# A change to a kernel

A Trainium2 kernel in raw Bass. Each change is traced through the code before it is run; then its result is given, and at the end why.

## The inputs

From the reference program:

~~~python
D_MODEL = 1024
BATCH = 1
SEQ = 512
DEPTH = 2
SSM_WIDTH = D_MODEL // 2
SSM_GROUP = 16
SSM_GROUPS = SSM_WIDTH // SSM_GROUP
SSM_STATE = 64
POOL_WIDTH = D_MODEL // 2
POOL_WINDOWS = (2, 4, 8, 16)
POOL_GROUP = POOL_WIDTH // len(POOL_WINDOWS)
HEAD_DIM = 64
N_HEADS = (D_MODEL // 2) // HEAD_DIM
N_KV_HEADS = 2
GQA_GROUP = N_HEADS // N_KV_HEADS
ATTN_WIDTH = N_HEADS * HEAD_DIM
KV_WIDTH = N_KV_HEADS * HEAD_DIM
BRANCH_WIDTH = D_MODEL // 2
N_BRANCH = 3
CMP_BLOCK = 32
CMP_STRIDE = 16
CMP_HIDDEN = 256
SEL_BLOCK = 64
SEL_TOP = 16
WINDOW = 512
Q_BLOCK = 64
ROPE_THETA = 10000.0
FF_HIDDEN = -(-8 * D_MODEL // (3 * 256)) * 256
DEEPNORM_ALPHA = (2 * DEPTH) ** 0.25
DEEPNORM_BETA = (8 * DEPTH) ** -0.25
LN_EPS = 1e-5
NEG = -1e30
IN_SIZES = (SSM_WIDTH, POOL_WIDTH, ATTN_WIDTH) + (KV_WIDTH,) * 6 + (3 * N_HEADS, N_BRANCH * D_MODEL)
IN_WIDTH = sum(IN_SIZES)
IN_OFFSETS = tuple(sum(IN_SIZES[:i + 1]) for i in range(len(IN_SIZES) - 1))
~~~

The reference program's inputs, by name, type and shape:

~~~text
x: float32 [1, 512, 1024]
positions: int32 [1, 512]
w_in: float32 [2, 1024, 5400]
ssm_a_re: float32 [2, 32, 64]
ssm_a_im: float32 [2, 32, 64]
ssm_log_dt: float32 [2, 32]
ssm_b_re: float32 [2, 32, 64, 16]
ssm_b_im: float32 [2, 32, 64, 16]
ssm_c_re: float32 [2, 32, 16, 64]
ssm_c_im: float32 [2, 32, 16, 64]
ssm_d: float32 [2, 512]
ssm_w_glu: float32 [2, 512, 1024]
pool_w: float32 [2, 4, 128, 128]
pool_scale: float32 [2, 512]
cmp_pos: float32 [2, 2, 32, 64]
cmp_w1: float32 [2, 2, 2048, 256]
cmp_b1: float32 [2, 2, 256]
cmp_w2: float32 [2, 2, 256, 64]
w_branch: float32 [2, 3, 512, 1024]
w_out: float32 [2, 1024, 1024]
ln_g: float32 [2, 2, 1024]
ln_b: float32 [2, 2, 1024]
ffn_w_in: float32 [2, 1024, 5632]
ffn_w_out: float32 [2, 2816, 1024]
~~~

## The kernel

This version passes the check below. Parts that the changes do not touch are left out, as marked.

~~~python
import math
from contextlib import ExitStack
import numpy as np
import concourse.bass as bass
from concourse import mybir
D, S, L, P = 1024, 512, 2, 128
KD = D // P
FF = 2816
KF = FF // P
HD, CH, NCMP, CSTR = 64, 256, 31, 16
NP = 32
SG, SC, SN = 32, 16, 64
TAP, NCH = 8, S // 8
GP = SG // 2
# ... lines 15 to 17 left out
SCALE = HD ** -0.5
# ... lines 19 to 24 left out
NA1, NA2, NB1, NB2, NGL, NC, NO, NF, NG = 6, 4, 2, 4, 4, 10, KD, 2 * KF, KF
# ... lines 26 to 35 left out
NSLAB = OG + NG
ACT_OUTS = OGL
DGL, DC, DF = 0, 8, 40
DVE_OUTS = DF + NF
# ... lines 40 to 47 stand in the diff
CN = {}
_at = 0
for _n, _w in (("ident", P), ("rot", P), ("dmask", P), ("cadd", 4 * NP), ("c01", 4 * NP), ("icnt", 64), ("inv", 1), ("sum4", 24), ("sgn", 1)):
    CN[_n] = (_at, _at + _w)
    _at += _w
NCN = _at
def build_program(nc, wstream, w1s, smalls, norms, consts, xin, pos, out):
# ... lines 55 to 59 left out
    ADD, SUB, MUL, MAX, MIN = ALU.add, ALU.subtract, ALU.mult, ALU.max, ALU.min
    scr_u = nc.dram_tensor("scratch_u", (4, SC, 8, TAP, NCH), f32).ap()
    scr_x = nc.dram_tensor("scratch_x", (P, 4, D), f32).ap()
    scr_k = nc.dram_tensor("scratch_k", (4, SC, 8, 2 * P), f32).ap()
    base = -(-nc.sbuf_base // 32) * 32
    used = {}
    def place(name, at, shape, dt=f32):
        n = 1
        for d in shape[1:]:
            n *= d
        used[name] = (at, at + n)
        return nc.alloc_sbuf_tensor_at(name, shape, dt, offset=base + 4 * at)
    top = [0]
    def own(name, shape, dt=f32):
        n = 1
        for d in shape[1:]:
            n *= d
        n = -(-n // 8) * 8
        t = place(name, top[0], shape, dt)
        top[0] += n
        return t
    xf_at = top[0]
    top[0] += KD * S
    xh = own("xh", [P, KD, S], f32r)
    xl = own("xl", [P, KD, S], f32r)
    raw = own("raw", [P, 2, 1024])
    whi = own("whi", [P, 2, 1024], f32r)
    wlo = own("wlo", [P, 2, 1024], f32r)
    big_at = top[0]
    top[0] += 2 * KF * S
    hh = place("hh", big_at, [P, KF, S], f32r)
    hl = place("hl", big_at + KF * S, [P, KF, S], f32r)
    gates = place("gates", big_at, [P, 16, S])
    whi_end = place("whi_end", big_at, [P, 3, 1024], f32r)
    wlo_end = place("wlo_end", big_at + 3072, [P, 3, 1024], f32r)
    xt = place("xt", xf_at, [P, 4, D])
    w1 = place("w1", big_at, [P, 2, 16 * CH])
    nsh = place("nsh", big_at + 8192, [P, 4, S], f32r)
    nsl = place("nsl", big_at + 10240, [P, 4, S], f32r)
    plh = place("plh", xf_at, [P, 4, S], f32r)
    pll = place("pll", xf_at + 2048, [P, 4, S], f32r)
    glh = place("glh", big_at + 16384, [P, 4, S], f32r)
    gll = place("gll", big_at + 18432, [P, 4, S], f32r)
    upool = place("upool", big_at + 20480, [P, 4, S])
    ys_at = top[0]
    ysh = own("ysh", [P, 4, S], f32r)
    ysl = own("ysl", [P, 4, S], f32r)
    mgh = place("mgh", ys_at, [P, KD, S], f32r)
    mgl = place("mgl", big_at + 12288, [P, KD, S], f32r)
    cos_t = own("cos_t", [P, S])
    sin_t = own("sin_t", [P, S])
    kv_at = top[0]
# ... lines 112 to 118 stand in the diff
    vct = own("vct", [2 * NP, P])
    gq = own("gq", [P, 4, 24])
    tiny = own("tiny", [P, 64])
# ... lines 122 to 127 stand in the diff
        nonlocal at
        t = place(name, at, shape)
        at += -(-int(np.prod(shape[1:])) // 8) * 8
        return t
    eph = more("eph", [P, 2, GP, NCH])
    r8m = more("r8m", [P, GP, NCH])
    lam = more("lam", [P, 2, 9, GP])
    php = more("php", [P, 2, 9, GP])
# ... lines 136 to 141 stand in the diff
    tb = more("tb", [P, 576])
    gqt = place("gqt", at, [P, S])
    bch = place("bch", at, [P, 2, GP, SC])
    at += S
    assert at <= big_at + 20480, at - big_at
    at = big_at + 4096
    srot = more("srot", [P, 2, 4, NCH])
    gsc = more("gsc", [P, 2, 4, NCH])
    y8 = more("y8", [P, 4, 8, SC])
    assert at <= big_at + 6144
    yfm = place("yfm", big_at + 6144, [P, 4, S])
    at = xf_at
    vmat = more("vmat", [P, 2, 4, TAP * SC])
    vt = more("vt", [P, 2, 4, P])
    wmat = more("wmat", [P, 2, 4, 9 * SC])
    u8 = more("u8", [P, 8, NCH])
    assert at <= xf_at + 4096
    at = big_at + 8192
    toep_b = more("toep_b", [P, 8, P])
    wmat_b = more("wmat_b", [P, 2, 4, 9 * SC])
    u8_b = more("u8_b", [P, 8, NCH])
    assert at <= big_at + 8192 + 6 * S
    vmat_b = place("vmat_b", big_at + 2048, [P, 2, 4, TAP * SC])
    u8_d = place("u8_d", big_at + 8192 + 6 * S, [P, 8, NCH])
    vmats = (vmat, vmat_b)
    toeps, wmats, u8s = (toep, toep_b), (wmat, wmat_b), (u8, u8_b, u8_c, u8_d)
    ksh = place("ksh", used["toep"][0], [P, 2, S])
    ksh_c = place("ksh_c", big_at + 20480, [P, S])
    ygt = place("ygt", used["toep"][0], [P, S])
    kam = place("kam", ys_at, [SC, 8, P])
    skip = place("skip", ys_at + 1024, [SC, SG, SC])
    at = ys_at
    zpm = more("zpm", [P, 2, 2, S // 2])
    z2 = more("z2", [P, 2, 2, S // 2])
    zb = more("zb", [P, 2, 2, S])
    assert at <= ys_at + 4096
    sct = place("sct", ys_at + 2048, [P, 4, 256])
    hid = place("hid", big_at + 20480 + 1024, [P, 4, 2 * NP])
    hgt = place("hgt", big_at + 20480 + 1280, [P, 4, 2 * NP])
    hidt = place("hidt", big_at + 20480 + 1536, [P, CH])
# ... lines 182 to 189 stand in the diff
    qsh_b = more("qsh_b", [P, S])
    qraw_a = place("qraw_a", big_at + 11776, [P, S])
# ... lines 192 to 204 stand in the diff
    plb = place("plb", xf_at + 2048, [P, 4, S])
    gt = place("gt", kv_at, [P, S])
    gv = place("gv", kv_at + 512, [P, S])
    acc = place("acc", kv_at, [P, 2, S])
    tmp = place("tmp", kv_at + 1024, [P, 2, S])
    tg2 = place("tg2", big_at + 20480, [P, 2, S])
# ... lines 211 to 218 left out
    with ctx:
        ps = ctx.enter_context(nc.psum_tensor("ps", [P, 8, S], f32))
        def sem(name):
            return ctx.enter_context(nc.semaphore(name))
        raw_loaded = [sem("raw_loaded_even"), sem("raw_loaded_odd")]
        hi_ready, lo_ready, slab_done = sem("hi_ready"), sem("lo_ready"), sem("slab_done")
        act_out_freed, dve_out_freed = sem("act_out_freed"), sem("dve_out_freed")
        x_in = [sem("x_in_%d" % g) for g in range(4)]
        x_hi, x_ready = sem("x_hi"), sem("x_ready")
        consts_in, small_head_in, small_in = sem("consts_in"), sem("small_head_in"), sem("small_in")
        w1_in = [sem("w1_keys_in"), sem("w1_values_in")]
        rope_arg, rope_done = sem("rope_arg"), sem("rope_done")
        toep_zero = sem("toep_zero")
        qgate_psum, qgate_copied, qgate_tok, qgate_tanh = (sem(n) for n in ("qgate_psum", "qgate_copied", "qgate_tok", "qgate_tanh"))
        k_shifted, krot_done = [sem("k_rope_shifted"), sem("k_cmp_shifted")], sem("krot_done")
        vtok_psum, vtok_ready = sem("vtok_psum"), sem("vtok_ready")
        z_perm, z_ready = sem("z_perm"), sem("z_ready")
        z2_in = [sem("z2_keys_in"), sem("z2_values_in")]
        hid_tok, hid_copied, hid_psum, hid_biased, hid_ready = (
            sem(n) for n in ("hid_tok", "hid_copied", "hid_psum", "hid_biased", "hid_ready"))
        kc_psum, kc_ready = sem("kc_psum"), sem("kc_ready")
        masks_ready = sem("masks_ready")
        gelu_arg, gelu_tanh = sem("gelu_arg"), sem("gelu_tanh")
        dt_ready, angle_ready, sincos_ready = (sem(n) for n in ("dt_ready", "angle_ready", "sincos_ready"))
        lam_ready, eph_ready = (sem(n) for n in ("lam_ready", "eph_ready"))
        u_stored, u8_in = sem("u_stored"), [sem("u8_in_%d" % j) for j in range(4)]
        mats_even_ready, vt_psum, vt_ready, ka_psum, ka_copied, k_stored, k_zeroed = (
            sem(n) for n in ("mats_even_ready", "vt_psum", "vt_ready", "ka_psum", "ka_copied", "k_stored", "k_zeroed"))
        mats_ready = [mats_even_ready, sem("mats_odd_ready")]
        vmat_ready = sem("vmat_ready")
        toep_in = [sem("toep_in_even"), sem("toep_in_odd")]
# ... lines 250 to 255 stand in the diff
            sem(n) for n in ("s_psum", "s_max", "s_exp", "s_ratio", "p_first", "p_second", "s_tpsum", "pt_first", "pt_second", "o_psum", "o_hi", "o_ready"))
        pool_ready, mix_psum, mix_hi_ready, mix_ready = sem("pool_ready"), sem("mix_psum"), sem("mix_hi_ready"), sem("mix_ready")
        glu_tanh, glu_raw, glu_hi, glu_ready = sem("glu_tanh"), sem("glu_raw"), sem("glu_hi"), sem("glu_ready")
        mg_tanh, mg_raw, mg_hi, mg_ready = sem("mg_tanh"), sem("mg_raw"), sem("mg_hi"), sem("mg_ready")
        t_psum, ln_var, ln_sd, ln_scalars, ln_first, ln_second, xt_psum, ln_x = (
            sem(n) for n in ("t_psum", "ln_var", "ln_sd", "ln_scalars", "ln_first", "ln_second", "xt_psum", "ln_x"))
        ff_tanh, ff_raw, ff_hi, ff_ready = sem("ff_tanh"), sem("ff_raw"), sem("ff_hi"), sem("ff_ready")
        x_stored, x_back = sem("x_stored"), sem("x_back")
        out_done = sem("out_done")
# ... lines 265 to 281 left out
        def sbank(i):
            return 4 if i % 2 == 0 else 0
        def turned_at(i, kv):
            n = P * (i % 8 // 2 + 1)
            return (2, n * kv) if n <= S // 2 else (2 + kv, 0)
# ... lines 287 to 290 left out
        def att_bufs(j):
            return qraws[j % 2], qsh_b if j else qsh_a, pc_b if j else pc_a
        def smv(name, *shape):
            a, b = SM[name]
            v = sm[:, a:b]
# ... lines 296 to 301 left out
        def par_c(name, j):
            return smv(name, GP, SC)[:, 4 * j:4 * j + 4, :]
        def over(tab, q, n, j):
            return tab[:, q, 0:n, 4 * j:4 * j + 4].rearrange("p t g -> p g t").unsqueeze(3).to_broadcast([P, 4, n, SC])
# ... lines 306 to 354 left out
        def _(pool):
            def wait(signal, value):
                pool.drain()
                pool.wait_ge(signal, value)
                pool.tensor_tensor(carry[:, 0:1], carry[:, 1:2], carry[:, 1:2], ADD)
            head = 3 * GP
            def load_head(l):
                pool.dma_start(sm[:, 0:head], smalls[l, :, 0:head]).then_inc(small_head_in, 16)
            def load_small(l):
                pool.dma_start(sm[:, head:NSM], smalls[l, :, head:NSM]).then_inc(small_in, 16)
# ... lines 365 to 368 left out
            wait(x_in[3], 16)
            pool.dma_start(cn[:, :], consts).then_inc(consts_in, 16)
            pool.dma_start(kro[:, 0, :].bitcast(i32), pos.partition_broadcast(P)).then_inc(consts_in, 16)
            pool.dma_start(nrm[:, :, :], norms).then_inc(consts_in, 16)
            load_small(0)
            for j in range(4):
                pool.dma_start(scr_k[j, :, :, 0:P], toep[0:SC, :, :]).then_inc(k_zeroed, 16)
            def tt(o, a, b, op):
                return pool.tensor_tensor(o, a, b, op)
            def cmul(orr, oi, ar, ai, br, bi, t1, t2):
                tt(t1, ar, br, MUL)
                tt(t2, ai, bi, MUL)
                pool.drain()
                tt(orr, t1, t2, SUB)
                pool.drain()
                tt(t1, ar, bi, MUL)
                tt(t2, ai, br, MUL)
                pool.drain()
                return tt(oi, t1, t2, ADD)
            for l in range(L):
                if l:
                    wait(mix_ready, l * 4 + 1)
                    load_head(l)
                    load_small(l)
                wait(sincos_ready, l + 1)
# ... lines 394 to 397 left out
                for w in (1, 2, 4):
                    lo, n = slice(1, w + 1), slice(w + 1, 2 * w + 1)
# ... lines 400 to 407 left out
                while 2 * w < NCH:
# ... lines 409 to 411 left out
                    old, new = slice(0, w), slice(w, 2 * w)
                    cmul(eph[:, 0, :, new], eph[:, 1, :, new], eph[:, 0, :, old], eph[:, 1, :, old],
                         bc(st[:, 12, :], 2, w), bc(st[:, 13, :], 2, w), r8m[:, :, 0:w], r8m[:, :, w:2 * w])
                    pool.drain()
# ... lines 416 to 421 stand in the diff
                    q, q_shift, _ = att_bufs(j)
                    for a in range(0, P, HD):
                        h = HD // 2
                        pool.dma_start(q_shift[a:a + h, :], q[a + h:a + HD, :]).then_inc(q_shifted, 16)
                        pool.dma_start(q_shift[a + h:a + HD, :], q[a:a + h, :]).then_inc(q_shifted, 16)
# ... lines 427 to 429 left out
                for t in range(4):
                    wait(slab_done, l * NSLAB + OC + 15 + t + 3)
                    pool.dma_start(xt[:, t, :], (scr_x if l else xin)[:, t, :]).then_inc(x_back, 16)
        @block.tensor
        def _(pe):
            def products(bank, slot, blocks, hi, lo, first=True, last=True):
                for i, (blk, k) in enumerate(blocks):
                    wh = whi[:, slot, blk * P:blk * P + P]
                    wl = wlo[:, slot, blk * P:blk * P + P]
                    pe.matmul(ps[:, bank, :], wh, hi[:, k, :], start=first and i == 0, stop=False)
                    pe.matmul(ps[:, bank, :], wh, lo[:, k, :], start=False, stop=False)
                    m = pe.matmul(ps[:, bank, :], wl, hi[:, k, :], start=False, stop=last and i == len(blocks) - 1)
                return m
            def x_slab(h, c, bank, freed, o):
                pe.wait_ge(lo_ready, h * 2 + (c + 3))
                pe.wait_ge(freed, o)
                products(bank, c % 2, [(k, k) for k in range(KD)], xh, xl).then_inc(slab_done, 1)
            def x_quarter(n, half, g, x_before):
                cols = slice(2 * P * half, 2 * P * half + 2 * P)
                dst = ps[:, 4 + n % 2, cols]
                pe.wait_ge(x_ready, x_before + 4 * half + g + 1)
                for k in (2 * g, 2 * g + 1):
# ... lines 452 to 457 left out
                    m = pe.matmul(dst, wl, xh[:, k, cols], start=False, stop=k == KD - 1)
                return m
            def residual(n, fh):
                if n % 2 == 0 and fh == 0:
                    pe.wait_ge(x_back, (n // 2 + 1) * 64)
                for t in range(4):
                    for m in range(4):
                        pe.matmul(ps[:, tile_bank(fh, t), P * m:P * m + P], xt[:, t, P * (4 * fh + m):P * (4 * fh + m) + P], ident,
# ... lines 466 to 550 left out
            ident = cnv("ident")
            for l in range(L):
# ... lines 553 to 562 left out
                wg = smv("wg", KD, 32)
# ... lines 564 to 583 left out
                pe.wait_ge(krot_done, l * 3 + 3)
# ... lines 585 to 599 left out
                def s5_kernels(b, j):
                    if j:
                        pe.wait_ge(ka_copied, b)
                    pe.wait_ge(mats_ready[j % 2], l * 2 + (j // 2 + 1))
                    for q in range(2):
                        for g in range(4):
                            for par in range(2):
                                rows = slice(64 * par, 64 * par + 64)
# ... lines 608 to 624 left out
                def s5_outputs(b, j):
# ... lines 626 to 641 left out
                    for gp in range(4):
                        for q in range(2):
                            for par in range(2):
                                rows = slice(64 * par, 64 * par + 64)
# ... lines 646 to 665 left out
                for i in range(2):
                    for j in range(2):
                        rows = slice(64 * j, 64 * j + 2 * NP)
                        m = pe.transpose(ps[:, 6 + j, 2 * NP * i:2 * NP * i + 2 * NP], hidt[rows, P * i:P * i + P], ident[rows, rows])
# ... lines 670 to 676 left out
                w2 = smv("w2", 4, HD)
                for h in range(2):
                    for m2 in range(2):
                        pe.matmul(ps[64 * h:64 * h + 64, 6, 0:NCMP], w2[:, m2, :], hgt[:, m2, NP * h:NP * h + NCMP],
                                  start=m2 == 0, stop=m2 == 1)
                for h in range(2):
                    for m2 in range(2):
                        m = pe.matmul(ps[NP * h:NP * h + NCMP, 7, 0:HD], hgt[:, 2 + m2, NP * h:NP * h + NCMP], w2[:, 2 + m2, :],
                                      start=m2 == 0, stop=m2 == 1)
                m.then_inc(kc_psum, 1)
# ... lines 687 to 703 left out
                def compressed_scores(j, bank):
                    q = att_bufs(j)[0]
                    for t in range(4):
                        m = pe.matmul(ps[:, bank, 2 * NP * t:2 * NP * t + 2 * NP], q[:, P * t:P * t + P], kct[:, :], start=True, stop=True)
                    m.then_inc(cs_psum, 1)
                def compressed_turned(j):
                    pc = att_bufs(j)[2]
                    for t in range(4):
                        m = pe.transpose(ps[0:2 * NP, 3, P * t:P * t + P], pc[:, t, :, :].rearrange("p v n -> p (v n)"), ident)
                    m.then_inc(cs_tpsum, 1)
# ... lines 714 to 725 stand in the diff
                def turned(i):
                    t = i % 8 // 2
                    pe.wait_ge(p_first, l * 32 + (i + 1))
                    pe.wait_ge(p_second, l * 32 + (i + 1))
# ... lines 730 to 736 stand in the diff
                    if i % 8 == 0:
                        pe.wait_ge(o_ready, l * 4 + (j + 1))
                    pe.wait_ge(pt_first, l * 32 + (i + 1))
                    if t > 1:
                        pe.wait_ge(pt_second, l * 16 + (4 * j + (i % 8 - 3)))
                    for k in range(t + 1):
                        for kv in range(2):
                            pe.matmul(ps[64 * kv:64 * kv + 64, 7, P * t:P * t + P], vtok[:, br, k, 64 * kv:64 * kv + 64],
                                      probt[:, i % 2, kv, P * k:P * k + P], start=i % 8 == 0 and k == 0, stop=False)
                    if i % 8 == 3:
                        pe.wait_ge(cs_tready, l * 4 + (j + 1))
                    if br and t:
# ... lines 749 to 753 left out
                def part_slab(n, k0, k1):
                    if k0 == 0:
                        pe.wait_ge(lo_ready, l * NSLAB + (n + 3))
                        pe.wait_ge(act_out_freed, ao + (n + 2))
                    m = products(6, n % 2, [(k, k) for k in range(k0, k1)], xh, xl, k0 == 0, k1 == KD)
                    if k1 == KD:
# ... lines 760 to 765 stand in the diff
                pe.wait_ge(act_out_freed, b1_evicted(10))
                pe.wait_ge(x_state_taken, l * 4 + 4)
                scores(1)
                pe.wait_ge(yfm_in, l * 4 + 3)
                part_slab(OB1 + 11, 0, KD)
                def mix(g):
# ... lines 772 to 775 left out
                    pe.matmul(ps[:, mix_bank(g), :], smv("wpool", 4, P)[:, g, :], pla[:, g, :], start=True, stop=True).then_inc(mix_psum, 1)
                for i in range(32):
# ... lines 778 to 781 left out
                    if u == 6 and j < 3:
                        pe.wait_ge(q_ready, l * 4 + (j + 3))
# ... lines 784 to 818 left out
                for c in range(2 * NC):
                    q, pr = c % 5, c // 5
                    first = do + DC + 8 * pr
                    bank = (0, 2, 0, 1, 2)[q]
# ... lines 823 to 834 left out
                    products(bank + 1, c % 2, four_up, hi, lo).then_inc(slab_done, 1)
# ... lines 836 to 846 left out
        def _(act):
            def split_hi(h, c):
                act.wait_ge(raw_loaded[c % 2], (h + (c // 2 + 1)) * 16)
                act.wait_ge(slab_done, h * 2 + (c + 1))
                act.activation(whi[:, c % 2, :], raw[:, c % 2, :], ACT.Copy).then_inc(hi_ready, 1)
            def split_end_hi(c, slot, free):
                act.wait_ge(raw_loaded[c % 2], (c // 2 + 1) * 16)
                act.wait_ge(slab_done, free + 3)
                act.activation(whi_end[:, slot, :], raw[:, c % 2, :], ACT.Copy).then_inc(hi_ready, 1)
            def split_next_hi(c, free):
                act.wait_ge(raw_loaded[c % 2], (c // 2 + 1) * 16)
                act.wait_ge(slab_done, free + 3)
                act.activation(whi[:, c % 2, :], raw[:, c % 2, :], ACT.Copy).then_inc(hi_ready, 1)
# ... lines 860 to 928 left out
            for q in range(4):
                act.wait_ge(x_in[q], 16)
                act.activation(x_blocks(xh, q), x_part(xt, q), ACT.Copy).then_inc(x_hi, 1)
# ... lines 932 to 934 left out
            for l in range(L):
# ... lines 936 to 939 left out
                def a1_out(i):
                    slab_out(hl_ + i // 2, i % 2)
                    act.activation(pa[:, i, :], ps[:, i % 2 if i > 1 else 4 + i, :], ACT.Copy).then_inc(act_out_freed, 1)
# ... lines 943 to 949 left out
                act.activation(st[:, 0, :], smv("ldt"), ACT.Exp).then_inc(dt_ready, 1)
# ... lines 951 to 984 left out
                act.activation(gqt[:, :], ps[:, 7, :], ACT.Copy).then_inc(qgate_copied, 1)
# ... lines 986 to 1017 left out
                def load_toep(b, j):
                    act.wait_ge(k_stored, b * 16 + 16)
                    rows = scr_k[j].rearrange("c g x -> (c g) x")
# ... lines 1021 to 1028 left out
                act.activation(gq[:, :, :].rearrange("p t c -> p (t c)"), ps[:, 7, 0:96], ACT.Tanh, scale=0.5).then_inc(qgate_tanh, 1)
# ... lines 1030 to 1038 left out
                for j in range(2):
                    rows = slice(64 * j, 64 * j + 2 * NP)
# ... lines 1041 to 1051 left out
                def y_back(b, j, bank):
                    act.wait_ge(yt_psum, b + 1)
                    act.activation(yfm[:, j, :].rearrange("p (h t n) -> p h t n", h=2, t=4),
                                   ps[:, bank, :].rearrange("p (t h n) -> p h t n", h=2, t=4), ACT.Copy).then_inc(yfm_in, 1)
                def b1_split(i):
                    split_hi(hl_ + OB1 // 2, i)
                def u_out(i, n, bank):
                    slab_out(hl_, n)
                    act.activation(upool[:, i, :], ps[:, bank, :], ACT.Copy).then_inc(act_out_freed, 1)
                def gate_out(g, n, bank):
                    slab_out(hl_, n)
                    act.activation(gates[:, g, :], ps[:, bank, :], ACT.Tanh, scale=0.5).then_inc(act_out_freed, 1)
                def query_out(j, n, bank):
                    slab_out(hl_, n)
                    act.activation(att_bufs(j)[0][:, :], ps[:, bank, :], ACT.Copy, scale=SCALE).then_inc(act_out_freed, 1)
                def b1_out(i):
                    n, bank = OB1 + i, 6 if i == 11 else b1_bank(i)
                    if i == 9:
                        query_out(0, n, bank)
                    elif i < 8 and i % 2 == 0:
                        u_out(i // 2, n, bank)
                    else:
                        gate_out({8: 6, 10: 4, 11: 5}.get(i, i // 2), n, bank)
                a2_out(3)
                act.wait_ge(hid_psum, l + 1)
                b1 = smv("b1")
                for i in range(4):
                    x = act.activation(hid[:, i, :], ps[:, 6 + i // 2, 2 * NP * (i % 2):2 * NP * (i % 2) + 2 * NP], ACT.Identity, bias=b1[:, i:i + 1])
# ... lines 1080 to 1083 left out
                act.activation(hgt[:, :, :], hgt[:, :, :], ACT.Tanh, scale=GELU_B).then_inc(gelu_tanh, 1)
# ... lines 1085 to 1114 left out
                def compressed_exp(j):
                    act.wait_ge(cs_shift, l * 4 + (j + 1))
                    pc = att_bufs(j)[2]
                    act.activation(pc[:, :, :, :], pc[:, :, :, :], ACT.Exp).then_inc(cs_exp, 1)
                def exps(i):
# ... lines 1120 to 1133 stand in the diff
                    act.activation(nsh[:, j, :], ps[:, 7, :], ACT.Copy).then_inc(o_hi, 1)
                compressed_exp(0)
                exps(0)
                exps(1)
                scale(0)
                b1_out(11)
                def mix_hi(g):
                    act.wait_ge(mix_psum, l * 4 + (g + 1))
                    act.activation(plh[:, g, :], ps[:, mix_bank(g), :], ACT.Copy, scale=smv("psc")[:, g:g + 1]).then_inc(mix_hi_ready, 1)
                for i in range(32):
# ... lines 1144 to 1147 left out
                    if u < 4:
                        act.activation(probt[:, i % 2, :, 0:w], ps[:, 2, 0:2 * w].rearrange("p (v n) -> p v n", v=2), ACT.Copy).then_inc(pt_first, 1)
                    else:
                        act.activation(probt[:, i % 2, 0, 0:w], ps[:, 2, 0:w], ACT.Copy).then_inc(pt_first, 1)
# ... lines 1152 to 1155 left out
                    if i < 31:
                        scale(i + 1)
# ... lines 1158 to 1165 left out
                    if u == 1:
# ... lines 1167 to 1171 left out
                        act.activation(ygt[:, :], ygt[:, :], ACT.Tanh, scale=GELU_B).then_inc(gelu_tanh, 1)
                    if u == 0 and j:
                        compressed_exp(j)
                    if u == 2:
                        act.wait_ge(cs_tpsum, b + 1)
                        act.activation(pct[:, :], ps[0:2 * NP, 3, :], ACT.Copy).then_inc(cs_tready, 1)
                        act.wait_ge(ygelu_ready, b + 1)
                        act.activation(ysh[:, j, :].rearrange("p (n t) -> p n t", t=TAP), ygt[:, :].rearrange("p (t n) -> p n t", n=NCH), ACT.Copy, scale=0.5)\
                           .then_inc(ys_hi, 1)
                    if j < 3 and at and k1 == KD:
# ... lines 1182 to 1188 left out
                with act.Fori(0, NGL // 2) as i:
                    h = hl_ + OGL // 2 + i
                    for c in range(2):
                        split_hi(h, c + 1)
                        slab_out(h, c)
                        act.activation(gt[:, :], ps[:, 2 * c + 1, :], ACT.Tanh, scale=0.5).then_inc(glu_tanh, 1)
                        act.wait_ge(glu_raw, l * 4 + i * 2 + (c + 1))
                        act.activation(glh[:, ds(i * 2 + c, 1), :].rearrange("p a n -> p (a n)"), gv[:, :], ACT.Copy, scale=0.5).then_inc(glu_hi, 1)
                def merged_hi(pr):
                    act.wait_ge(mg_raw, l * 4 + pr + 1)
                    act.activation(mgh[:, 2 * pr:2 * pr + 2, :], acc[:, :, :], ACT.Copy, scale=0.5 / ALPHA).then_inc(mg_hi, 1)
# ... lines 1200 to 1213 left out
                def ff_pairs(h, i, first):
                    for c in range(4):
                        if not first or c == 3:
                            split_hi(h, c + 1)
                        if c % 2 == 0:
                            slab_out(h, c)
                            act.activation(ft[:, c // 2, :], ps[:, f_bank(first, c), :], ACT.Tanh, scale=0.5).then_inc(ff_tanh, 1)
# ... lines 1221 to 1232 left out
        def _(dve):
            def split_lo(h, c):
                dve.wait_ge(hi_ready, h * 2 + (c + 1))
                dve.tensor_tensor(wlo[:, c % 2, :], raw[:, c % 2, :], whi[:, c % 2, :].bitcast(f32), SUB).then_inc(lo_ready, 1)
            def split_end_lo(c, slot):
                dve.wait_ge(hi_ready, c + 1)
                dve.tensor_tensor(wlo_end[:, slot, :], raw[:, c % 2, :], whi_end[:, slot, :].bitcast(f32), SUB).then_inc(lo_ready, 1)
            def slab_out(h, c):
                dve.wait_ge(slab_done, h * 2 + (c + 3))
            def tt(o, a, b, op):
                return dve.tensor_tensor(o, a, b, op)
# ... lines 1244 to 1302 left out
            def last_scalars(t):
# ... lines 1304 to 1310 left out
                dve.tensor_scalar(xt[:, t, 0:S], ps[:, tile_bank(0, t), :], lnmv[:, t, 0:1], lnrs[:, t:t + 1], SUB, MUL).then_inc(ln_first, 1)
# ... lines 1312 to 1319 left out
            def halves(n, half, g, rt, last):
# ... lines 1321 to 1333 left out
                tt(block_view(xl, half, g), x, hi.bitcast(f32), SUB).then_inc(x_ready, 1)
# ... lines 1335 to 1367 left out
            dve.memset(tiny[:, 0:1], 0.0).then_inc(lo_ready, 2)
            dve.memset(tiny[:, 1:2], 0.0).then_inc(slab_done, 2)
            dve.memset(tiny[:, 2:3], 0.0).then_inc(act_out_freed, 2)
            dve.memset(tiny[:, 3:4], 0.0).then_inc(dve_out_freed, 4)
            dve.memset(tiny[:, 5:6], 0.0).then_inc(o_ready, 1)
            dve.memset(tiny[:, 6:7], 0.0).then_inc(mix_ready, 1)
            dve.memset(tiny[:, 7:8], 0.0).then_inc(y8_ready, 1)
            dve.memset(tiny[:, 8:9], 0.0).then_inc(q_ready, 1)
            dve.memset(tiny[:, 9:10], 0.0).then_inc(mg_tanh, 1)
# ... lines 1377 to 1383 left out
            def signed_phases():
                cosine_phase(sin_t[:, :], cos_t[:, :])
                dve.tensor_scalar(sin_t[:, :], sin_t[:, :], cnv("sgn"), None, MUL).then_inc(rope_arg, 1)
                dve.tensor_copy(identb[:, :], cnv("ident")).then_inc(masks_ready, 1)
# ... lines 1388 to 1390 left out
            for q in range(4):
# ... lines 1392 to 1395 left out
                tt(xl[:, v[0], v[1]].rearrange(four, j=P), x, xh[:, v[0], v[1]].rearrange(four, j=P).bitcast(f32), SUB).then_inc(x_ready, 2)
# ... lines 1397 to 1399 left out
            for l in range(L):
# ... lines 1401 to 1426 left out
                for n, i in enumerate((2, 0, 1)):
# ... lines 1428 to 1431 left out
                    if i < 2:
                        tt(kro[:, i, :], rt1[:, :], rt2[:, :], ADD).then_inc(krot_done, 1)
                    else:
                        v = "p (m e) -> p m e"
                        tt(zpm[:, 0, :, :].rearrange("p e m -> p m e"), rt1[:, :].rearrange(v, e=2), rt2[:, :].rearrange(v, e=2), ADD)\
                            .then_inc(krot_done, 1)
                    dve.drain()
                    if i == 2:
                        dve.memset(tiny[:, 0:1], 0.0).then_inc(z_perm, 1)
# ... lines 1441 to 1455 left out
                def input_blocks():
                    dve.drain()
                    t1, t2 = ta[:, 0:256].rearrange("p (g c) -> p g c", g=GP), tb[:, 0:256].rearrange("p (g c) -> p g c", g=GP)
                    cmul(bch[:, 0, :, :], bch[:, 1, :, :], bc(coef[:, 0, :], 2, SC), bc(coef[:, 1, :], 2, SC),
                         smv("bre", GP, SC), smv("bim", GP, SC), t1, t2)
                def input_mats(b, j):
# ... lines 1462 to 1468 left out
                    vmat, g4 = vmats[j % 2], slice(4 * j, 4 * j + 4)
                    t1, t2 = ta[:, 0:512].rearrange(v4, g=4, c=SC), tb[:, 0:512].rearrange(v4, g=4, c=SC)
                    cmul(vmat[:, 0, :, :].rearrange("p g (t c) -> p g t c", c=SC), vmat[:, 1, :, :].rearrange("p g (t c) -> p g t c", c=SC),
                         over(lam, 0, 8, j), over(lam, 1, 8, j), taps(bch[:, 0, g4, :], 8), taps(bch[:, 1, g4, :], 8), t1, t2).then_inc(vmat_ready, 1)
                def output_mats(b, j):
# ... lines 1474 to 1477 left out
                    t1, t2 = ta[:, :].rearrange(v4, g=4, c=SC), tb[:, :].rearrange(v4, g=4, c=SC)
                    cmul(wmat[:, 0, :, :].rearrange("p g (t c) -> p g t c", c=SC), wmat[:, 1, :, :].rearrange("p g (t c) -> p g t c", c=SC),
                         over(lam, 0, 9, j), over(lam, 1, 9, j), taps(par_c("cre", j), 9), taps(par_c("cim", j), 9), t1, t2, neg_i=True)\
                        .then_inc(mats_ready[j % 2], 1)
                def skips():
                    tt(skip[:, :, :], bc(cnv("ident")[0:SC, 0:SC], 1, SG), bc(smv("dsk")[0:SC, :], 2, SC), MUL)
                dve.memset(zb[:, :, 1, S - 8:S], 0.0)
                dve.wait_ge(small_in, (l + 1) * 16)
                def add_positions(j):
                    dve.wait_ge(z2_in[j], (l + 1) * 64)
                    z = z2[:, j, :, :].rearrange("p h n -> p (h n)")
                    for a in range(2):
                        n = S - 8 * a
                        x = tt(zb[:, j, a, 0:n].rearrange("p (n t) -> p n t", t=8), z[:, 8 * a:S].rearrange("p (n t) -> p n t", t=8),
                               bc(smv("pos")[:, 16 * j + 8 * a:16 * j + 8 * a + 8], 1, n // 8), ADD)
# ... lines 1493 to 1503 left out
                a2_lo(3)
                skips()
                output_mats(l * 4, 0)
                def b1_lo(i):
# ... lines 1508 to 1516 stand in the diff
                    if j == 0:
                        dve.wait_ge(eph_ready, l + 1)
                    dve.wait_ge(x_state_psum, b + 1)
                    xs = [ps[:, 1, 4 * NCH * q:4 * NCH * (q + 1)] for q in range(2)]
# ... lines 1521 to 1550 left out
                dve.wait_ge(kc_psum, l + 1)
                for h in range(2):
                    rows = slice(HD * h, HD * h + HD)
                    dve.tensor_scalar(kct[rows, NP * h:NP * h + NCMP], ps[rows, 6, 0:NCMP], 0.5, None, MUL)
                for h in range(2):
                    rows = slice(NP * h, NP * h + NCMP)
                    x = dve.tensor_scalar(vct[rows, HD * h:HD * h + HD], ps[rows, 7, 0:HD], 0.5, None, MUL)
# ... lines 1558 to 1569 left out
                def rope(j):
                    q, q_shift, _ = att_bufs(j)
                    if j == 0:
                        dve.wait_ge(qrot_psum, l + 1)
                    else:
# ... lines 1575 to 1588 stand in the diff
                def over_heads(name):
                    return cnv(name).rearrange("p (t n) -> p t n", n=NP).unsqueeze(2).to_broadcast([P, 4, 2, NP])
                def compressed_in(j, bank):
                    dve.wait_ge(cs_psum, l * 4 + (j + 1))
                    pc = att_bufs(j)[2]
                    tt(pc[:, :, :, :], ps[:, bank, 0:8 * NP].rearrange("p (t v n) -> p t v n", v=2, n=NP), over_heads("cadd"), ADD).then_inc(cs_taken, 1)
                def compressed_shift(j):
                    pc = att_bufs(j)[2]
# ... lines 1597 to 1599 left out
                    tt(pc[:, :, :, :], pc[:, :, :, :], per_column(mc), SUB).then_inc(cs_shift, 1)
                def compressed_scale(j):
                    pc = att_bufs(j)[2]
# ... lines 1603 to 1612 left out
                def max_part(i):
                    n = P * (i % 8 // 2 + 1)
                    dve.wait_ge(s_psum, l * 32 + (i + 1))
                    dve.tensor_reduce(tiny[:, 28 + 8 * (i % 3):30 + 8 * (i % 3)], ps[:, sbank(i):sbank(i) + 2, 0:n], AX.X, MAX,
                                      negate=True).then_inc(s_max, 1)
                def scale(i):
                    j, t, br = i // 8, i % 8 // 2, i % 2
                    n = P * (t + 1)
                    sums, rat = tiny[:, 30 + 8 * (i % 3):32 + 8 * (i % 3)], tiny[:, 52 + 2 * (i % 3):54 + 2 * (i % 3)]
                    dve.wait_ge(s_exp, l * 32 + (i + 1))
                    dve.reciprocal(rat, sums)
# ... lines 1624 to 1630 stand in the diff
                def gelu_in(j):
                    dve.wait_ge(yfm_in, l * 4 + (j + 1))
                    y = yfm[:, j, :]
                    tt(ygt[:, :], y, y, MUL)
# ... lines 1635 to 1639 left out
                    dve.wait_ge(gelu_tanh, l * 5 + (j + 2))
                    dve.scalar_tensor_tensor(ygt[:, :], ygt[:, :], 1.0, yfm[:, j, :], ADD, MUL).then_inc(ygelu_ready, 1)
                def gelu_low(j):
                    dve.wait_ge(ys_hi, l * 4 + (j + 1))
# ... lines 1644 to 1650 stand in the diff
                max_part(0)
                split_lo(hl_, OAT)
                max_part(1)
                scale(0)
# ... lines 1655 to 1660 left out
                def pool_means(g):
# ... lines 1662 to 1665 left out
                    dve.scalar_tensor_tensor(pla[:, g, w:S], v[:, w:S], 1.0 / w, upool[:, g, w:S], MUL, SUB)
                    dve.drain()
                    return tt(pla[:, g, 0:w], v[:, 0:w], upool[:, g, 0:w], SUB)
                def mix_low(g):
                    dve.wait_ge(mix_hi_ready, l * 4 + (g + 1))
                    dve.scalar_tensor_tensor(pll[:, g, :], ps[:, mix_bank(g), :], smv("psc")[:, g:g + 1], plh[:, g, :].bitcast(f32), MUL, SUB)\
                       .then_inc(mix_ready, 1)
                for i in range(32):
# ... lines 1674 to 1678 left out
                    if i < 31:
                        scale(i + 1)
                    if u == 0 and j:
                        heads_low(j - 1)
                    if i < 30:
                        max_part(i + 2)
# ... lines 1685 to 1690 stand in the diff
                        if j:
                            compressed_scale(j)
                        gelu_in(j)
                    if u == 2:
                        gelu_out(j)
# ... lines 1696 to 1703 stand in the diff
                    if j == 1 and u in (2, 5, 6, 7):
                        pool_sums(1 if u < 7 else 2, {2: 1, 5: 2, 6: 3, 7: 2}[u])
                    if j == 2 and u in (2, 3):
                        pool_sums(u, 3)
# ... lines 1708 to 1717 left out
                with dve.Fori(0, NGL // 2) as i:
                    h = hl_ + OGL // 2 + i
                    for c in range(2):
# ... lines 1721 to 1725 left out
                        dve.scalar_tensor_tensor(gll[:, o, :].rearrange("p a n -> p (a n)"), gv[:, :], 0.5,
                                                 glh[:, o, :].rearrange("p a n -> p (a n)").bitcast(f32), MUL, SUB).then_inc(glu_ready, 1)
                        dve.drain()
                        dve.memset(tiny[:, 0:1], 0.0).then_inc(dve_out_freed, 2)
                def low_parts(pr):
                    dve.wait_ge(mg_hi, l * 4 + pr + 1)
                    dve.scalar_tensor_tensor(mgl[:, 2 * pr:2 * pr + 2, :], acc[:, :, :], 0.5 / ALPHA, mgh[:, 2 * pr:2 * pr + 2, :].bitcast(f32), MUL, SUB)\
# ... lines 1733 to 1771 left out
                def ff_pairs(h, i, first):
                    for c in range(4):
# ... lines 1774 to 1779 left out
                        else:
# ... lines 1781 to 1785 left out
                            dve.scalar_tensor_tensor(hl[:, o, :].rearrange("p a n -> p (a n)"), fb[:, p, :], 0.5 / ALPHA,
                                                     hh[:, o, :].rearrange("p a n -> p (a n)").bitcast(f32), MUL, SUB).then_inc(ff_ready, 1)
                            dve.drain()
                            dve.memset(tiny[:, 0:1], 0.0).then_inc(dve_out_freed, 2)
# ... lines 1790 to 1794 left out
def packed(v):
# ... lines 1796 to 1801 left out
    for l in range(L):
# ... lines 1803 to 1836 left out
        br = [w_br[l, 0], w_br[l, 1], w_br[l, 2][heads]]
# ... lines 1838 to 1843 left out
        def by_tokens(w):
            rows = w.reshape(-1, 2, P, 2, 4, P).transpose(3, 0, 2, 1, 4, 5)
# ... lines 1846 to 1855 left out
    sm = np.zeros((L, P, NSM), f)
# ... lines 1857 to 1868 left out
    dsk = np.zeros((L, P, SG), f)
# ... lines 1870 to 1874 left out
    wg = np.zeros((L, P, KD, 32), f)
# ... lines 1876 to 1924 left out
~~~

## The check

Each version is built for the chip and then run in the instruction-level simulator with its race detector on. The run must end, and the outputs must be finite and agree with the reference within bounds. A version can fail by a data race, a semaphore race, a deadlock, NaN or inf, wrong values, a read of memory that it has not written, or a refusal by the build. The simulator fills memory that was never written with NaN and refuses most reads of bytes that still belong to an earlier tile.

## Change 1, to the kernel above

~~~diff
--- before.py
+++ after.py
@@ -40,8 +40,8 @@
 SM = {}
 _at = 0
 for _n, _w in (("are", GP), ("aim", GP), ("ldt", GP), ("bre", GP * SC), ("bim", GP * SC), ("cre", GP * SC),
-               ("cim", GP * SC), ("dsk", SG), ("psc", 4), ("b1", 4), ("wg", KD * 32), ("wpool", 4 * P),
-               ("w2", 4 * HD), ("pos", 2 * SC)):
+               ("cim", GP * SC), ("psc", 4), ("b1", 4), ("wpool", 4 * P), ("wg", KD * 32),
+               ("w2", 4 * HD), ("pos", 2 * SC), ("dsk", SG)):
     SM[_n] = (_at, _at + _w)
     _at += _w
 NSM = _at
@@ -112,7 +112,6 @@
     kro = own("kro", [P, 2, S])
     vtok = own("vtok", [P, 2, 4, P])
     toep = own("toep", [P, 8, P])
-    sm = own("sm", [P, NSM])
     nrm = own("nrm", [P, L, 32])
     cn = own("cn", [P, NCN])
     kct = own("kct", [P, 2 * NP])
@@ -122,6 +121,7 @@
     carry = own("carry", [1, 8])
     identb = own("identb", [P, P], mybir.dt.bfloat16)
     dmaskb = own("dmaskb", [P, P], mybir.dt.bfloat16)
+    sm = own("sm", [P, NSM])
     pa = place("pa", big_at + 8192, [P, 10, S])
     at = big_at + 8192 + 10 * S
     def more(name, shape):
@@ -136,6 +136,7 @@
     coef = more("coef", [P, 2, GP])
     rp = more("rp", [P, 9, GP])
     st = more("st", [P, 16, GP])
+    at = big_at + 17408
     u8_c = more("u8_c", [P, 8, NCH])
     hst = more("hst", [P, 2, 4, NCH + 1])
     ta = more("ta", [P, 576])
@@ -182,8 +183,10 @@
     rt1 = place("rt1", big_at + 20480 + 512, [P, S])
     rt2 = place("rt2", big_at + 20480 + 1024, [P, S])
     at = big_at + 12288
-    prob = more("prob", [P, 3, 2, S])
+    prob = more("prob", [P, 2, 2, S])
     probt = more("probt", [P, 2, 2, S])
+    kh_b = place("kh_b", at, [P, 2, S], f32r)
+    at += 2 * S
     pct = more("pct", [2 * NP, S])
     pc_b = more("pc_b", [P, 4, 2, NP])
     qraw_b = more("qraw_b", [P, S])
@@ -192,13 +195,16 @@
     qsh_a = place("qsh_a", big_at + 3584, [P, S])
     pc_a = place("pc_a", big_at + 10880, [P, 4, 2, NP])
     qraws = (qraw_a, qraw_b)
-    qhi = place("qhi", big_at + 19200, [P, S], f32r)
-    qlo = place("qlo", big_at + 19712, [P, S], f32r)
-    qhi_b = place("qhi_b", used["nsh"][0] + 3 * S, [P, S], f32r)
-    qlo_b = [place("qlo_b%d" % n, used["nsl"][0] + n * S, [P, S], f32r) for n in (2, 3)]
-    qhis, qlos = (qhi, qhi_b, qhi, qhi_b), (qlo, qlo_b[0], qlo, qlo_b[1])
-    krh = place("krh", used["sm"][0] + SM["bre"][0], [P, 2, S], f32r)
-    krl = place("krl", used["kro"][0], [P, 2, S], f32r)
+    q_a0 = place("q_a0", big_at + 19200, [P, S], f32r)
+    q_b0 = place("q_b0", big_at + 19712, [P, S], f32r)
+    q_a1 = place("q_a1", used["nsh"][0] + 3 * S, [P, S], f32r)
+    q_b1 = [place("q_b1_%d" % n, used["nsl"][0] + n * S, [P, S], f32r) for n in (2, 3)]
+    q_parts = ((q_a0, q_b0), (q_a1, q_b1[0]), (q_a0, q_b0), (q_a1, q_b1[1]))
+    kh_a = place("kh_a", used["sm"][0] + SM["bre"][0], [P, 2, S], f32r)
+    kl_a = place("kl_a", used["kro"][0], [P, 2, S], f32r)
+    kl_b = place("kl_b", used["sm"][0] + SM["wg"][0], [P, 2, S], f32r)
+    kro_b = place("kro_b", used["kl_b"][0], [P, 2, S])
+    k_high, k_low = (kh_a, kh_b), (kl_a, kl_b)
     qt1 = place("qt1", used["toep"][0] + S, [P, S])
     assert at <= big_at + 20480
     pla = place("pla", xf_at, [P, 4, S])
@@ -250,6 +256,7 @@
         x_state_psum, x_state_taken, h_ready, y_psum, y8_ready, yt_psum, yfm_in = (sem(n) for n in ("x_state_psum", "x_state_taken", "h_ready", "y_psum", "y8_ready", "yt_psum", "yfm_in"))
         ygelu_ready, ys_hi, ys_ready = sem("ygelu_ready"), sem("ys_hi"), sem("ys_ready")
         qrot_psum, q_shifted, q_ready = sem("qrot_psum"), sem("q_shifted"), sem("q_ready")
+        keys_split, keys_moved = sem("keys_split"), sem("keys_moved")
         cs_psum, cs_taken, cs_shift, cs_exp, cs_ready, cs_tpsum, cs_tready = (
             sem(n) for n in ("cs_psum", "cs_taken", "cs_shift", "cs_exp", "cs_ready", "cs_tpsum", "cs_tready"))
         s_psum, s_max, s_exp, s_ratio, p_first, p_second, s_tpsum, pt_first, pt_second, o_psum, o_hi, o_ready = (
@@ -416,6 +423,13 @@
                 pool.tensor_copy(r8m[:, :, :], bc(rp[:, 8, :], 2, NCH))
                 pool.drain()
                 pool.memset(r8m[:, :, 0:1], 0.0).then_inc(eph_ready, 1)
+                wait(krot_done, l * 3 + 2)
+                pool.wait_ge(kc_psum, l + 1)
+                pool.wait_ge(mats_ready[0], l * 2 + 1)
+                for rows in (slice(0, HD), slice(HD, P)):
+                    pool.dma_start(k_low[1][rows, :, :].bitcast(f32), kro[HD:P, :, :]).then_inc(keys_moved, 16)
+                wait(keys_moved, l * 48 + 32)
+                pool.dma_start(kro[HD:P, :, :], kro[0:HD, :, :]).then_inc(keys_moved, 16)
                 def shift_q(j):
                     slab = first_slab(j - 1)
                     wait(act_out_freed, l * ACT_OUTS + 2 + (slab + 1))
@@ -714,12 +728,10 @@
                 def scores(i):
                     t, br = i % 8 // 2, i % 2
                     n = P * (t + 1)
-                    qh, ql = qhis[i // 8], qlos[i // 8]
-                    for a, b in ((qh, krh), (ql, krh), (qh, krl)):
-                        for kv in range(2):
-                            rows = slice(64 * kv, 64 * kv + 64)
-                            pe.matmul(ps[:, sbank(i) + kv, 0:n], a[rows, P * t:P * t + P], b[rows, br, 0:n],
-                                      start=a is qh and b is krh, stop=False)
+                    for kv in range(2):
+                        q = q_parts[i // 8][kv]
+                        for k in (k_high[kv], k_low[kv]):
+                            pe.matmul(ps[:, sbank(i) + kv, 0:n], q[:, P * t:P * t + P], k[:, br, 0:n], start=k is k_high[kv], stop=False)
                     for kv in range(2):
                         m = pe.matmul(ps[:, sbank(i) + kv, P * t:n], identb[:, :], dmaskb[:, :], start=False, stop=True)
                     m.then_inc(s_psum, 1)
@@ -730,7 +742,7 @@
                     for k in range(t + 1):
                         for kv in range(2):
                             bank, at = turned_at(i, kv)
-                            m = pe.transpose(ps[:, bank, at + P * k:at + P * k + P], prob[:, i % 3, kv, P * k:P * k + P], ident)
+                            m = pe.transpose(ps[:, bank, at + P * k:at + P * k + P], prob[:, i % 2, kv, P * k:P * k + P], ident)
                     m.then_inc(s_tpsum, 1)
                 def weighted(i):
                     j, t, br = i // 8, i % 8 // 2, i % 2
@@ -760,6 +772,7 @@
                         m.then_inc(slab_done, 1)
                 pe.wait_ge(ka_copied, l * 4 + 4)
                 pe.wait_ge(masks_ready, 2)
+                pe.wait_ge(keys_split, l + 1)
                 pe.wait_ge(q_ready, l * 4 + 2)
                 compressed_scores(0, 3)
                 scores(0)
@@ -1120,14 +1133,14 @@
                     n = P * (i % 8 // 2 + 1)
                     act.wait_ge(s_max, l * 32 + (i + 1))
                     for kv in range(2):
-                        x = act.activation(prob[:, i % 3, kv, 0:n], ps[:, sbank(i) + kv, 0:n], ACT.Exp,
+                        x = act.activation(prob[:, i % 2, kv, 0:n], ps[:, sbank(i) + kv, 0:n], ACT.Exp,
                                            bias=tiny[:, 28 + 8 * (i % 3) + kv:29 + 8 * (i % 3) + kv],
                                            accum_out=tiny[:, 30 + 8 * (i % 3) + kv:31 + 8 * (i % 3) + kv])
                     x.then_inc(s_exp, 1)
                 def scale(i):
                     n = P * (i % 8 // 2 + 1)
                     act.wait_ge(s_ratio, l * 32 + (i + 1))
-                    act.activation(prob[:, i % 3, 0, 0:n], prob[:, i % 3, 0, 0:n], ACT.Copy, scale=tiny[:, 52 + 2 * (i % 3):53 + 2 * (i % 3)])\
+                    act.activation(prob[:, i % 2, 0, 0:n], prob[:, i % 2, 0, 0:n], ACT.Copy, scale=tiny[:, 52 + 2 * (i % 3):53 + 2 * (i % 3)])\
                        .then_inc(p_first, 1)
                 def heads_out(j):
                     act.wait_ge(o_psum, l * 4 + (j + 1))
@@ -1508,9 +1521,14 @@
                     split_lo(hl_ + OB1 // 2, i)
                 def key_parts():
                     dve.drain()
-                    dve.tensor_copy(krh[:, :, :], kro[:, :, :])
-                    dve.drain()
-                    tt(krl[:, :, :], kro[:, :, :], krh[:, :, :].bitcast(f32), SUB)
+                    dve.wait_ge(keys_moved, l * 48 + 48)
+                    whole = (kro, kro_b)
+                    for v in range(2):
+                        dve.tensor_copy(k_high[v][:, :, :], whole[v][:, :, :])
+                    dve.drain()
+                    for v in range(2):
+                        x = tt(k_low[v][:, :, :], whole[v][:, :, :], k_high[v][:, :, :].bitcast(f32), SUB)
+                    x.then_inc(keys_split, 1)
                 def scan(b, j):
                     g4 = slice(4 * j, 4 * j + 4)
                     dve.drain()
@@ -1575,14 +1593,21 @@
                         dve.wait_ge(q_shifted, l * 192 + 64 * j)
                     tt(qt1[:, :], q[:, :], cos_t[:, :], MUL)
                     tt(q_shift[:, :], q_shift[:, :] if j else ps[:, 5, :], sin_t[:, :], MUL)
-                def query_parts(j):
+                def query_high(j):
                     q, q_shift, _ = att_bufs(j)
                     dve.drain()
                     tt(q[:, :], qt1[:, :], q_shift[:, :], ADD)
                     dve.drain()
-                    dve.tensor_copy(qhis[j][:, :], q[:, :])
-                    dve.drain()
-                    tt(qlos[j][:, :], q[:, :], qhis[j][:, :].bitcast(f32), SUB).then_inc(q_ready, 1)
+                    for v in range(2):
+                        rows = slice(HD * v, HD * v + HD)
+                        dve.tensor_copy(q_parts[j][v][rows, :], q[rows, :])
+                def query_low(j):
+                    q = att_bufs(j)[0]
+                    dve.drain()
+                    for v in range(2):
+                        rows, other = slice(HD * v, HD * v + HD), slice(HD - HD * v, P - HD * v)
+                        x = tt(q_parts[j][v][other, :], q[rows, :], q_parts[j][v][rows, :].bitcast(f32), SUB)
+                    x.then_inc(q_ready, 1)
                 mc, sc, al = tiny[:, 0:8], tiny[:, 8:16], tiny[:, 16:24]
                 def per_column(x):
                     return x.rearrange("p (t v) -> p t v", v=2).unsqueeze(3).to_broadcast([P, 4, 2, NP])
@@ -1624,7 +1649,7 @@
                     dve.drain()
                     tt(rat, rat, gq[:, t, 6 * j + 1 + br:6 * j + 5 + br:3], MUL).then_inc(s_ratio, 1)
                     dve.drain()
-                    dve.tensor_scalar(prob[:, i % 3, 1, 0:n], prob[:, i % 3, 1, 0:n], rat[:, 1:2], None, MUL).then_inc(p_second, 1)
+                    dve.tensor_scalar(prob[:, i % 2, 1, 0:n], prob[:, i % 2, 1, 0:n], rat[:, 1:2], None, MUL).then_inc(p_second, 1)
                 def heads_low(j):
                     dve.wait_ge(o_hi, l * 4 + (j + 1))
                     tt(nsl[:, j, :], ps[:, 7, :], nsh[:, j, :].bitcast(f32), SUB).then_inc(o_ready, 1)
@@ -1644,7 +1669,8 @@
                     dve.scalar_tensor_tensor(ysl[:, j, :].rearrange("p (n t) -> p n t", t=TAP), ygt[:, :].rearrange("p (t n) -> p n t", n=NCH), 0.5,
                                              ysh[:, j, :].rearrange("p (n t) -> p n t", t=TAP).bitcast(f32), MUL, SUB).then_inc(ys_ready, 1)
                 rope(0)
-                query_parts(0)
+                query_high(0)
+                query_low(0)
                 scan(l * 4 + 3, 3)
                 compressed_in(0, 3)
                 compressed_shift(0)
@@ -1685,6 +1711,8 @@
                     if u == 0 and j:
                         compressed_in(j, 3)
                         compressed_shift(j)
+                    if u == 5 and j < 3:
+                        query_low(j + 1)
                     if k0 == 0 and at < 3:
                         split_lo(hl_, first_slab(j) + at + 1)
                     if u == 1:
@@ -1696,8 +1724,8 @@
                     if u == 3 and j < 3:
                         rope(j + 1)
                     if u == 4 and j < 3:
-                        query_parts(j + 1)
-                    if u == 5:
+                        query_high(j + 1)
+                    if u == 6:
                         gelu_low(j)
                     if j == 0 and u in (2, 3, 6, 7):
                         pool_sums(0, u - 2 if u < 4 else u - 4)
~~~

### Trace

**Step 1. Hunks in order.**
- SM table: `dsk` goes last, `wpool` goes before `wg`; NSM is unchanged.
- `sm` becomes the last `own`.
- `at = big_at + 17408` before `u8_c`.
- `prob` drops from 3 slots to 2; `kh_b` is new.
- Query and key buffers are renamed: `q_parts`, `k_high`, `k_low`; `kl_b` and `kro_b` sit at `SM["wg"]`.
- New semaphores `keys_split` and `keys_moved`.
- Pool: waits plus three DMAs that duplicate key rows.
- PE `scores`: two 128-row products per kv head instead of three 64-row ones; `turned` uses `i % 2`; new wait on `keys_split`.
- ACT `exps` and `scale`: slot `i % 2`.
- DVE: `key_parts` for two heads, `query_parts` split in two, `query_low` at u=5, `gelu_low` moved to u=6.

**Step 2. SM offsets.** are, aim and ldt take 0..48; bre, bim, cre and cim take 48..1072; psc 1072; b1 1076; wpool 1080..1592; wg 1592..1848; w2 1848..2104; pos 2104..2136; dsk 2136..2168. `kh_a` starts at 48 and takes 1024 words, exactly to 1072, so it touches neither psc nor b1. `kl_b` takes 1592..2616 and spares wpool. It runs 448 words past `sm`, where nothing else was placed because `sm` is now last. `head = 3 * GP` still matches.

**Step 3. Space.** In words: 18432 before `big`, +22528 = 40960, ysh/ysl 45056, cos/sin 46080, kro/vtok/toep 49152, nrm 49216, cn (730, rounded to 736) 49952, kct 50016, vct 50144, gq 50240, tiny 50304, carry 50312, identb 50440, dmaskb 50568, sm 52736. `kl_b` ends at 50568 + 2616 = 53184 words = 212736 bytes. The Trainium skill's SBUF page gives 224 KiB less 16 KiB of DMA scratch, 212992 bytes, which leaves 256. The value of `nc.sbuf_base` is not printed. If it holds more than the scratch plus 256 bytes, the build refuses. This stays a small open risk.

**Step 4. The big area.** eph 13312..15360, r8m ..16384, lam ..16672, php ..16960, coef ..16992, rp ..17136, st ..17392. Then u8_c 17408..17920, hst ..18440, ta ..19016, tb ..19592, and gqt/bch ..20104, below 20480. Attention side: prob 12288..14336, probt ..16384, kh_b 16384..17408, pct 17408..17920. So `kh_b` misses `u8_c` exactly, and the later attention addresses are unchanged.

**Step 5. Does writing kh_b destroy a live lam, rp or st?** The printed lam readers are `input_mats` and `output_mats` on DVE. `key_parts` already overwrote cre and cim, which `output_mats` reads, so its call must follow the last of those. Pool reads st and rp before `eph_ready`, and `keys_moved` comes later in Pool order. The body of `scan` is partly left out; whether it reads php or lam cannot be seen. Its printed wait on `eph_ready` suggests eph and r8m, which `kh_b` does not touch.

**Step 6. Are eph and r8m safe from the moved probt?** `scan(l * 4 + 3, 3)` precedes `max_part(0)` on DVE. `exps(0)` waits for `s_max`, and the probt copies come later on ACT (for u > 3, head 1's come later on DVE). All of them are ordered after the last scan.

**Step 7. Who still reads wg, w2, pos and dsk when the DMA lands?** w2 is read by the matmuls that end in `m.then_inc(kc_psum, 1)`. Matmuls complete in program order, so `pool.wait_ge(kc_psum, l + 1)` covers w2. The `wg` gate work is earlier on PE. `add_positions` and `skips()` precede `output_mats(l * 4, 0)`, whose increment meets `mats_ready[0]` at l*2+1. `small_in` was awaited by DVE before those. All four are covered.

**Step 8. Is `krot_done` at l*3+2 enough?** DVE runs i = 2, 0, 1, so value 2 covers only `kro[:, 0]`. Taken alone, the wait is short of `kro[:, 1]`. But PE passes `pe.wait_ge(krot_done, l * 3 + 3)` before its `kc_psum` increment, and Pool waits for that too. The ordering holds transitively.

**Step 9. DMA counts.** The first two DMAs bring the semaphore to l*48+32, each with its full 16, and the wait wants exactly that sum. The third overwrites `kro[HD:P]` only after both reads have landed, and brings 48. DVE waits for l*48+48. Layer 1 begins at 48 and ends at 96. No partial count can satisfy either wait.

**Step 10. Key values.** After the moves kro holds head 0 in both halves and `kro_b` holds head 1 in both. High copies, a drain, then subtraction in place into `kl_a` (= kro) and `kl_b` (= kro_b), at identical addresses. The increment sits on the last subtraction, and PE waits for `keys_split` l+1 before `scores(0)`.

**Step 11. Query values.** For v=0, rows 0..64 take the high part and 64..128 the low. For v=1, rows 64..128 take the high part and 0..64 the low. All 128 rows are written. Contracting with k_high gives qh·kh + ql·kh, and with k_low qh·kl + ql·kl, the correct product. `start` is true only on k_high; the mask matmul closes each bank. In `query_low` both inputs start in the same quadrant, so the two-input hang condition of the VectorE page is absent. The output starts 64 partitions away; that page models input and output quadrants separately and names no ban.

**Step 12. Is `q_ready` late?** It starts at 1, and `query_low(0)` gives 2. For j=0, `query_low(1)` at DVE u=5 gives 3, and PE at u=6 wants j+3 = 3. DVE reaches u=5 after `max_part(7)`, which needs scores(7), not scores(8). For j=2 the sum is 5, wanted at i=22. No cycle forms.

**Step 13. Two prob slots.** `exps(2)` overwrites slot 0, which `turned(0)` reads. On ACT the prelude is exps(0), exps(1), scale(0); iteration 0 then copies the turned probabilities into probt before `scale(1)`. The position of `exps(i + 2)` is left out; the prelude pattern puts it after `scale(i + 1)`, hence after the wait for `s_tpsum` that the probt copy needs. At i=15 and i=29 the same distance of two holds. DVE's write in `scale(i)` precedes `turned(i)` through `p_second`. `tiny` keeps its three slots.

**Step 14. Moved DVE calls.** `gelu_low(j)` at u=6 reads ygt, next written by `gelu_in(j + 1)` at u=1, and `qt1` lies at toep+512, beyond ygt. `query_low` opens with a drain. The q_a1 and q_b1 buffers keep their old addresses and parity.

**Step 15. Can Pool and DVE lock?** `key_parts` waits for Pool, Pool for `kc_psum`, and that for the DVE gelu work. The `key_parts` call is left out. It must follow all `output_mats`, and scores need it only afterwards. Nothing printed closes a cycle.

**Step 16. Layer 1 reload.** `load_small(1)` now also overwrites `kl_b`. It already overwrote the old `krh`, read through scores(31), behind `wait(mix_ready, 5)`. The new reader is the same `scores` on the same queue, so its last read falls where the old one did.

**Step 17. Weighing.** No certain fault was found. The remaining risks are the 256-byte margin, the unseen `exps` call, and the unseen `key_parts` call. The riskiest new access is the DMA into `kl_b` over w2, closed by `pool.wait_ge(kc_psum, l + 1)`. The forecast is a pass.

Verdict before the run: it passes the check (chance of passing: 77 in 100).

### Result

The version read memory that it had not written, or went out of bounds.

~~~text
RuntimeError: Attempt to read data for sbuf tensor kro_b_146 (id: 103) accessed memory that's potentially conflicting with
  - kl_b_145 (line 71, 
~~~

## Trying a fix

The message, cut after "line 71,", refuses a read through `kro_b` of bytes that belong to `kl_b`; line 71 is listed for `kl_b` and, counted in the source, is the `return nc.alloc_sbuf_tensor_at` of `place`. Both names cover the same words from `SM["wg"]`. The change's Pool loop writes head 1 as `k_low[1][rows, :, :].bitcast(f32)`, that is `kl_b`. After `keys_moved` reaches l*48+48, `key_parts` reads `whole[1]`, `kro_b`, which nothing had written. The data is there and ordered, but owned by the other tensor; the bitcast changes only the dtype. The repair must write and read the whole keys under one name. Writing `kro_b` matches head 0, where `kro` is written and read and only then becomes `kl_a`. The printed query parts are read through their writers' names, so no second slip shows.

~~~diff
--- before.py
+++ after.py
@@ -428,5 +428,5 @@
                 pool.wait_ge(mats_ready[0], l * 2 + 1)
                 for rows in (slice(0, HD), slice(HD, P)):
-                    pool.dma_start(k_low[1][rows, :, :].bitcast(f32), kro[HD:P, :, :]).then_inc(keys_moved, 16)
+                    pool.dma_start(kro_b[rows, :, :], kro[HD:P, :, :]).then_inc(keys_moved, 16)
                 wait(keys_moved, l * 48 + 32)
                 pool.dma_start(kro[HD:P, :, :], kro[0:HD, :, :]).then_inc(keys_moved, 16)
~~~

Both row halves of `kro_b` are now written under the name that `key_parts` reads, and the subtraction then hands the same addresses to `kl_b`, the tensor that `scores` reads, just as `kro` becomes `kl_a`. Dtype, shape, addresses and the counts 32 and 48 stay as they were, and the build has already accepted the space. What remains is a fault later in the run that this refusal hid, likely in a left-out reader of `lam`, `w2` or `prob`. Chance of passing: 85 in 100.

The patched version passed the check.

The run confirms that the mixed name set off the refusal, and that the waits at l*3+2, l*48+32 and l*48+48 pass as they stand. The patch adds no order: the same DMAs move the same bytes to the same addresses, so it quiets the check while the program does the same work. It gives up no overlap and no part of the change, and no other printed place needs mending. The patched version was not run on a chip.

## Why change 1 failed

The deciding rule is the check's own, stated in its text: most reads of bytes that still belong to an earlier tile, here `kl_b`, are refused. Before the change `key_parts` read the keys as `kro`, the name DVE had written them under. The patch changes none of the bytes that the DMA moves, and the full count is awaited, which the Trainium skill's DMA page gives as the sign that all data landed. By the code a chip would read the right keys.

The trace in hindsight. Step 10 went wrong. "After the moves kro holds head 0 in both halves and `kro_b` holds head 1 in both" treats an address as a name. It was never asked which name the DMAs write. The two printed lines to set side by side were `k_high, k_low = (kh_a, kh_b), (kl_a, kl_b)` and `whole = (kro, kro_b)`. Step 9 had counted these DMAs without noting the name they write.

Step 17 named this very DMA as the riskiest new access, but closed it only against the older w2 data. It also ranked the 256-byte margin of step 3 among the remaining risks; the build accepted the space, since the refusal came from a read in the simulated run.

Step 8 holds: PE passes `pe.wait_ge(krot_done, l * 3 + 3)` before the increment of `kc_psum` that Pool awaits. The patched version keeps Pool's wait at l*3+2 and passed.

To carry over. When a change places two named tensors over the same bytes, write beside each read the name used by the last write before it. In this simulator a write through one alias, here a DMA, does not make the bytes readable through the other for most reads, even with equal address, shape and element size and a correct wait.
